# A change to a kernel

A Trainium2 kernel in Tile. Each change is traced through the code before it is run; then its result is given, and at the end why.

## The inputs

From the reference program:

~~~python
D_MODEL = 1024
BATCH = 1
SEQ = 2048
DEPTH = 1
D_MIX = D_MODEL
HEAD_DIM = 64
W_A = D_MIX // 4
W_B = D_MIX // 4
W_C = D_MIX - W_A - W_B
N_HEADS_A = W_A // HEAD_DIM
N_Q_HEADS = W_C // HEAD_DIM
GQA_GROUP = 4
N_KV_HEADS = N_Q_HEADS // GQA_GROUP
KV_W = N_KV_HEADS * HEAD_DIM
CHUNK = 128
CONV_WIDTH = 31
CONV_PAD = CONV_WIDTH // 2
WINDOW = 128
BLOCK = 128
N_BUCKETS = 32
MAX_DISTANCE = 128
LN_EPS = 1e-5
NEG_INF = -1e30
DEEPNORM_ALPHA = (2 * DEPTH) ** 0.25
DEEPNORM_BETA = (8 * DEPTH) ** -0.25
SPLITS = (W_A, W_A, W_A,
          W_B, W_B, W_B,
          W_C, KV_W, KV_W, W_C)
D_IN = 3 * W_A + 3 * W_B + 2 * W_C + 2 * KV_W
kernel_name = 'hybrid_gmlp_conformer_swa_deepnorm'
_drawn_inputs = setup_inputs
def setup_inputs(seed: int = 0) -> dict:
    key = jax.random.key(seed)
    ks = jax.random.split(key, 20)
    f32 = jnp.float32
    nrm = lambda k, shape: jax.random.normal(k, shape, f32)
    return {
        'x': nrm(ks[0], (BATCH, SEQ, D_MODEL)),
        'ln_in_g': 1.0 + 0.05 * nrm(ks[1], (D_MODEL,)),
        'ln_in_b': 0.02 * nrm(ks[2], (D_MODEL,)),
        'w_in': nrm(ks[3], (DEPTH, D_MODEL, D_IN)) * D_MODEL ** -0.5,
        'gmlp_ln_g': 1.0 + 0.05 * nrm(ks[4], (DEPTH, W_A)),
        'gmlp_ln_b': 0.02 * nrm(ks[5], (DEPTH, W_A)),
        'w_spatial': nrm(ks[6], (DEPTH, N_HEADS_A, CHUNK, CHUNK)) * CHUNK ** -0.5,
        'b_spatial': 1.0 + 0.1 * nrm(ks[7], (DEPTH, N_HEADS_A, CHUNK)),
        'conv_w': nrm(ks[8], (DEPTH, CONV_WIDTH, W_B)) * CONV_WIDTH ** -0.5,
        'conv_b': 0.02 * nrm(ks[9], (DEPTH, W_B)),
        'conv_ln_g': 1.0 + 0.05 * nrm(ks[10], (DEPTH, W_B)),
        'conv_ln_b': 0.02 * nrm(ks[11], (DEPTH, W_B)),
        'attn_sink': 0.5 * nrm(ks[12], (DEPTH, N_Q_HEADS)),
        'rel_bias': 0.5 * nrm(ks[13], (N_BUCKETS, N_Q_HEADS)),
        'w_out': nrm(ks[14], (DEPTH, D_MIX, D_MODEL)) * (D_MIX ** -0.5) * DEEPNORM_BETA,
        'post_ln_g': 1.0 + 0.05 * nrm(ks[15], (DEPTH, D_MODEL)),
        'post_ln_b': 0.02 * nrm(ks[16], (DEPTH, D_MODEL)),
    }
def setup_inputs(seed=0):
    import zlib
    import numpy as np
    out = dict(_drawn_inputs(seed))
    spreads = {}
    factors = {'gmlp_ln_g': 8.0,
     'gmlp_ln_b': 45.328,
     'b_spatial': 5.95,
     'conv_b': 8.0,
     'conv_ln_g': 8.0,
     'conv_ln_b': 43.067,
     'attn_sink': 64.0,
     'rel_bias': 5.396,
     'post_ln_b': 2.861}
    for name, (base, spread) in spreads.items():
        noise = np.random.default_rng([zlib.crc32(name.encode()), seed]).standard_normal(out[name].shape)
        drawn = base * np.exp(spread * noise) if base else spread * noise
        out[name] = __import__('jax').numpy.asarray(drawn.astype(out[name].dtype))
    for name, factor in factors.items():
        out[name] = (out[name] * factor).astype(out[name].dtype)
    return out
~~~

## The kernel

This version passes the check below.

~~~python
import numpy as np
import concourse.bass as bass
import concourse.tile as tile
from concourse import mybir
from concourse.masks import make_identity
F32 = mybir.dt.float32
F32R = mybir.dt.float32r
AF = mybir.ActivationFunctionType
ALU = mybir.AluOpType
PSUM = bass.MemoryType.PSUM
DRAM = bass.MemoryType.DRAM
P = 128
SEQ = 2048
D = 1024
NT = SEQ // P
NK = D // P
CH = 512
NC = SEQ // CH
TPC = CH // P
EPS = 1e-5
ALPHA = 2.0 ** 0.25
NEG = -1e30
KW = 31
PAD = 15
NH = 8
HD = 64
LOOK = 1
BUCKET_STARTS = (8, 12, 16, 23, 32, 46, 64, 91)
AU, AV, AG = 0, 256, 512
BA, BB, BG = 768, 1024, 1280
CQ, CK, CV, CG = 1536, 2048, 2176, 2304
def bucket_onehot():
    hot = np.zeros((33, 512), np.float32)
    for j in range(511):
        rel = j - 255
        n = abs(rel)
        b = n if n < 8 else 7 + sum(n >= s for s in BUCKET_STARTS)
        hot[b + (16 if rel > 0 else 0), j] = 1.0
        if n > 128:
            hot[32, j] = 1.0
    return hot
def trunk_kernel(
    tc, x, ln_in_g, ln_in_b, w_in, gmlp_ln_g, gmlp_ln_b, w_spatial, b_spatial,
    conv_w, conv_b, conv_ln_g, conv_ln_b, attn_sink, rel_bias, w_out,
    post_ln_g, post_ln_b, onehot, out,
):
    nc = tc.nc
    V, S, G, T, SY = nc.vector, nc.scalar, nc.gpsimd, nc.tensor, nc.sync
    xr = x[0]
    win = w_in[0].rearrange("(k p) e -> p k e", p=P)
    outr = out[0]
    def f32(ap):
        return ap.bitcast(F32)
    constp = tc.alloc_tile_pool(name="constp", bufs=1)
    dram = tc.alloc_tile_pool(name="dramp", bufs=1, space=DRAM)
    xhat_d = dram.tile([SEQ, D], F32, name="xhat_d")
    gv_d = dram.tile([SEQ, 256], F32, name="gv_d")
    spo_d = dram.tile([2, P, SEQ], F32, name="spo_d")
    yh_d = dram.tile([4, P, SEQ], F32, name="yh_d")
    yl_d = dram.tile([4, P, SEQ], F32, name="yl_d")
    qh_d = dram.tile([NH * HD, SEQ], F32, name="qh_d")
    ql_d = dram.tile([NH * HD, SEQ], F32, name="ql_d")
    kh_d = dram.tile([P, SEQ], F32, name="kh_d")
    kl_d = dram.tile([P, SEQ], F32, name="kl_d")
    v_d = dram.tile([NT, P, 2, 2, HD], F32, name="v_d")
    g_d = dram.tile([NH * HD, SEQ], F32, name="g_d")
    woh_d = dram.tile([P, 2, NK, CH], F32, name="woh_d")
    wol_d = dram.tile([P, 2, NK, CH], F32, name="wol_d")
    tb_d = dram.tile([NH, 512], F32, name="tb_d")
    rep_d = dram.tile([P, NH, 512], F32, name="rep_d")
    ident = constp.tile([P, P], F32, name="ident")
    make_identity(nc, ident)
    nhalf = constp.tile([P, 1], F32, name="nhalf")
    G.memset(nhalf, -0.5)
    xtp = tc.alloc_tile_pool(name="xtp", bufs=1)
    wsp = tc.alloc_tile_pool(name="wsp", bufs=3)
    p_ln = tc.alloc_tile_pool(name="p_ln", bufs=2, side="right", reuse_waits="tile")
    psp = tc.alloc_tile_pool(name="psp", bufs=2, space=PSUM)
    xc = [xtp.tile([P, 2, NK, CH], F32R, tag=f"xc{c}", name=f"xc{c}") for c in range(NC)]
    def rstd_of(pool, var, tag, scale=1.0):
        ve = pool.tile([P, 1], F32, tag=tag + "e", name=tag + "e", bufs=3)
        G.tensor_scalar(out=ve, in0=var, scalar1=scale, scalar2=EPS, op0=ALU.mult, op1=ALU.add)
        rs = pool.tile([P, 1], F32, tag=tag + "r", name=tag + "r", bufs=3)
        G.tensor_tensor(out=rs, in0=ve, in1=nhalf, op=ALU.pow)
        return rs
    def stats(pool, srcs, tag):
        st = pool.tile([P, len(srcs), 6], F32, tag=tag + "s", name=tag + "s", bufs=3)
        for j, s in enumerate(srcs):
            V.bn_stats(out=st[:, j, :], in_=s)
        mv = pool.tile([P, 2], F32, tag=tag + "m", name=tag + "m", bufs=3)
        V.bn_aggr(out=mv, in_=st)
        return mv
    def norm_affine(dst, src, mv, rs, g, b, op0=ALU.subtract):
        V.scalar_tensor_tensor(out=dst, in0=src, scalar=mv[:, 0:1], in1=g,
                               op0=op0, op1=ALU.mult)
        V.scalar_tensor_tensor(out=dst, in0=dst, scalar=rs, in1=b,
                               op0=ALU.mult, op1=ALU.add)
    def prep_w(col, name):
        raw = wsp.tile([P, NK, P], F32, tag="wraw", name="raw_" + name, bufs=1)
        SY.dma_start(raw, win[:, :, col:col + P])
        hi = wsp.tile([P, NK, P], F32R, tag="whi", name="hi_" + name)
        S.copy(hi, raw)
        lo = wsp.tile([P, NK, P], F32R, tag="wlo", name="lo_" + name)
        G.tensor_tensor(out=lo, in0=raw, in1=f32(hi), op=ALU.subtract)
        return hi, lo
    def feat(w, c, name, o=0, n=CH, tag="psD"):
        ps = psp.tile([P, n], F32, tag=tag, name="ft_" + name)
        hi, lo = w
        for k in range(NK):
            xh, xl = xc[c][:, 0, k, o:o + n], xc[c][:, 1, k, o:o + n]
            T.matmul(ps, hi[:, k, :], xh, start=(k == 0), stop=False)
            T.matmul(ps, hi[:, k, :], xl, start=False, stop=False)
            T.matmul(ps, lo[:, k, :], xh, start=False, stop=(k == NK - 1))
        return ps
    xts = {}
    def load_x(t, parts=1):
        xts[t] = p_ln.tile([P, D], F32, tag="x", name=f"x{t}", bufs=3)
        w = D // parts
        for j in range(parts):
            cs = slice(j * w, (j + 1) * w)
            SY.dma_start(xts[t][:, cs], xr[t * P:(t + 1) * P, cs])
    load_x(0, 2)
    grow = p_ln.tile([P, D], F32, name="grow", bufs=1)
    brow = p_ln.tile([P, D], F32, name="brow", bufs=1)
    SY.dma_start(grow, ln_in_g.partition_broadcast(P))
    SY.dma_start(brow, ln_in_b.partition_broadcast(P))
    avh = p_ln.tile([P, NK, 256], F32R, name="avh", bufs=1)
    avl = p_ln.tile([P, NK, 256], F32R, name="avl", bufs=1)
    def prep_av(j):
        if j == 0:
            raw = wsp.tile([P, NK // 2, 256], F32, tag="wraw", name="raw_av0", bufs=1)
        else:
            raw = p_ln.tile([P, NK // 2, 256], F32, tag="vt", name="raw_av1", bufs=1)
        SY.dma_start(raw, win[:, j * 4:(j + 1) * 4, AV:AV + 256])
        for o in range(0, 4, 2):
            ks = slice(j * 4 + o, j * 4 + o + 2)
            S.copy(avh[:, ks, :], raw[:, o:o + 2, :])
            G.tensor_tensor(out=avl[:, ks, :], in0=raw[:, o:o + 2, :], in1=f32(avh[:, ks, :]),
                            op=ALU.subtract)
    def ln_tile(t):
        xt = xts.pop(t)
        if t % 2 == 1 and 1 < t < 3 * TPC:
            junk = xc[NC - 1][:, 1, NK - 2:NK, :].rearrange("p k t -> p (k t)")
            sm = p_ln.tile([P, 2], F32, tag="xss2", name=f"sm{t}", bufs=3)
            S.activation(junk, xt, AF.Copy, accum_out=sm[:, 0:1])
            V.tensor_scalar(out=sm[:, 0:1], in0=sm[:, 0:1], scalar1=-1.0 / D, scalar2=None, op0=ALU.mult)
            S.activation(junk, xt, AF.Square, bias=sm[:, 0:1], accum_out=sm[:, 1:2])
            rs = rstd_of(p_ln, sm[:, 1:2], "xs", 1.0 / D)
            norm_affine(xt, xt, sm, rs, grow, brow, ALU.add)
        else:
            mv = stats(p_ln, [xt[:, 0:512], xt[:, 512:1024]], "xs")
            rs = rstd_of(p_ln, mv[:, 1:2], "xs")
            norm_affine(xt, xt, mv, rs, grow, brow)
        SY.dma_start(xhat_d[t * P:(t + 1) * P, :], xt)
        c, o = t // TPC, (t % TPC) * P
        for hf in range(2):
            ps = psp.tile([P, 4, P], F32, tag="psA", name=f"xT{t}_{hf}")
            for j in range(4):
                k = hf * 4 + j
                T.transpose(ps[:, j, :], xt[:, k * P:(k + 1) * P], ident)
            ks = slice(hf * 4, hf * 4 + 4)
            S.copy(xc[c][:, 0, ks, o:o + P], ps)
            V.tensor_tensor(out=xc[c][:, 1, ks, o:o + P], in0=ps,
                            in1=f32(xc[c][:, 0, ks, o:o + P]), op=ALU.subtract)
    def av_tile(t):
        c, o = t // TPC, (t % TPC) * P
        ps = psp.tile([P, 256], F32, tag="psB", name=f"av{t}")
        for k in range(NK):
            xh, xl = xc[c][:, 0, k, o:o + P], xc[c][:, 1, k, o:o + P]
            T.matmul(ps, xh, avh[:, k, :], start=(k == 0), stop=False)
            T.matmul(ps, xh, avl[:, k, :], start=False, stop=False)
            T.matmul(ps, xl, avh[:, k, :], start=False, stop=(k == NK - 1))
        gv = p_ln.tile([P, 256], F32, tag="gv", name=f"gv{t}")
        S.activation(gv, ps, AF.Gelu_apprx_tanh)
        SY.dma_start(gv_d[t * P:(t + 1) * P, :], gv)
    def split_store(ps, hd, ld, scale, pool, bufs, n=CH):
        hi = pool.tile([P, n], F32R, tag="shi", name="shi", bufs=bufs)
        lo = pool.tile([P, n], F32R, tag="slo", name="slo", bufs=bufs)
        if scale is None:
            S.copy(hi, ps)
            V.tensor_tensor(out=lo, in0=ps, in1=f32(hi), op=ALU.subtract)
        else:
            S.activation(hi, ps, AF.Copy, scale=scale)
            V.scalar_tensor_tensor(out=lo, in0=ps, scalar=scale, in1=f32(hi),
                                   op0=ALU.mult, op1=ALU.subtract)
        SY.dma_start(hd, f32(hi))
        SY.dma_start(ld, f32(lo))
    def keys(c, o, n):
        ps = feat(wck, c, f"ck{c}_{o}", o, n)
        ts = slice(c * CH + o, c * CH + o + n)
        split_store(ps, kh_d[:, ts], kl_d[:, ts], None, p_ln, 1, n)
    def values(c, o, n):
        ps = feat(wcv, c, f"cv{c}_{o}", o, n)
        nb = n // P
        tm = p_ln.tile([P, n], F32, tag="tmp", name=f"cvt{c}_{o}", bufs=1)
        S.copy(tm, ps)
        pt = psp.tile([P, nb, 2, HD], F32, tag="psE", name=f"cvT{c}_{o}")
        for j in range(nb):
            T.transpose(pt[:, j, :, :].rearrange("p a d -> p (a d)"), tm[:, j * P:(j + 1) * P], ident)
        vt = p_ln.tile([P, nb, 2, 2, HD], F32R, tag="vt", name=f"vt{c}_{o}", bufs=1)
        for j in range(nb):
            src = pt[:, j, :, :]
            S.copy(vt[:, j, :, 0, :], src)
            V.tensor_tensor(out=vt[:, j, :, 1, :], in0=src,
                            in1=f32(vt[:, j, :, 0, :]), op=ALU.subtract)
        b0 = c * TPC + o // P
        SY.dma_start(v_d[b0:b0 + nb].rearrange("b p a l d -> p b a l d"), f32(vt))
    load_x(1)
    prep_av(0)
    prep_av(1)
    load_x(2)
    wck = wcv = None
    for t in range(NT + LOOK):
        if t < NT:
            ln_tile(t)
            if t + 3 < NT:
                load_x(t + 3)
        if t == 0:
            wck = prep_w(CK, "ck")
        if t == 1:
            wcv = prep_w(CV, "cv")
        u = t - LOOK
        if u < 0:
            continue
        av_tile(u)
        if u == 2:
            keys(0, 0, 256)
        if u == 3:
            values(0, 0, 256)
        if u == 4:
            keys(0, 256, 256)
        if u == 5:
            values(0, 256, 256)
        if u >= 2 * TPC and u % TPC == 1:
            keys(u // TPC - 1, 0, CH)
        if u >= 2 * TPC and u % TPC == 3:
            values(u // TPC - 1, 0, CH)
    keys(NC - 1, 0, CH)
    values(NC - 1, 0, CH)
    plan = [(BB, "bb", 0), (BA, "ba", 0), (BB + P, "bb", 1), (BA + P, "ba", 1),
            (AU, "au", 0), (AG, "ag", 0), (AU + P, "au", 1), (AG + P, "ag", 1)]
    plan += [(CQ + a * P, "cq", a) for a in range(4)]
    plan += [(CG + a * P, "cg", a) for a in range(2)]
    plan += [(BG + a * P, "bg", a) for a in range(2)]
    plan += [(CG + a * P, "cg", a) for a in range(2, 4)]
    wts = {}
    def want(n):
        if n < len(plan) and n not in wts:
            wts[n] = prep_w(plan[n][0], f"f{n}")
    want(0)
    p_ln.release()
    pm = tc.alloc_tile_pool(name="pm", bufs=2, side="right", reuse_waits="tile")
    hot = pm.tile([33, 512], F32, tag="shi", name="hot")
    SY.dma_start(hot, onehot)
    rb = pm.tile([33, NH], F32, name="rb", bufs=1)
    SY.dma_start(rb[0:32, :], rel_bias)
    V.memset(rb[32:33, :], NEG)
    ps = psp.tile([NH, 512], F32, tag="psE", name="ps_tb")
    T.matmul(ps, rb, hot, start=True, stop=True)
    tb = pm.tile([NH, 512], F32, tag="slo", name="tb")
    S.copy(tb, ps)
    SY.dma_start(tb_d, tb)
    SY.dma_start(rep_d, tb_d.partition_broadcast(P))
    cw = pm.tile([P, 2, KW + 1], F32, name="cw", bufs=1)
    cpar = pm.tile([P, 3, 2], F32, name="cpar", bufs=1)
    def prep_conv():
        cwr = pm.tile([KW, 256], F32, tag="cn", name="cwr")
        SY.dma_start(cwr, conv_w[0])
        for j, src in enumerate((conv_b, conv_ln_g, conv_ln_b)):
            SY.dma_start(cpar[:, j, :], src[0].rearrange("(a p) -> p a", p=P))
        ps = psp.tile([P, 2, KW + 1], F32, tag="psE", name="ps_cw")
        for a in range(2):
            T.transpose(ps[:, a, 0:KW], cwr[:, a * P:(a + 1) * P], ident[0:KW, 0:KW])
        V.tensor_copy(cw[:, :, 0:KW], ps[:, :, 0:KW])
    glu, acc, ybt = [], [], []
    sparena = pm.tile([P, SEQ], F32R, tag="acc", name="sparena")
    wth, wtl = sparena[:, 0:512], sparena[:, 512:1024]
    bsp, one = sparena[0:33, 1024:1536], sparena[0:33, 1536:1664]
    vgb = pm.tile([P, 2, 256], F32, tag="ug", name="vgb")
    def prep_spatial():
        SY.dma_start(vgb[:, 0, :], gmlp_ln_g[0].partition_broadcast(P))
        SY.dma_start(vgb[:, 1, :], gmlp_ln_b[0].partition_broadcast(P))
        wsr = pm.tile([P, 4, P], F32, tag="tmp", name="wsr")
        SY.dma_start(wsr, w_spatial[0].rearrange("h i j -> i h j"))
        bsr = pm.tile([1, 512], F32, tag="tmp", name="bsr")
        SY.dma_start(bsr, b_spatial.rearrange("o h i -> o (h i)"))
        V.memset(f32(bsp), 0.0)
        V.memset(f32(one), 1.0)
        V.tensor_copy(bsp[0:1, :], bsr)
        V.tensor_tensor(out=bsp[32:33, :], in0=bsr, in1=f32(bsp[0:1, :]), op=ALU.subtract)
        ps = psp.tile([P, 4 * P], F32, tag="psE", name="ps_wt")
        for h in range(4):
            T.transpose(ps[:, h * P:(h + 1) * P], wsr[:, h, :], ident)
        S.copy(wth, ps)
        V.tensor_tensor(out=wtl, in0=ps, in1=f32(wth), op=ALU.subtract)
    vsp = {}
    def vln_tile(t):
        gv = pm.tile([P, 256], F32, tag="cn", name=f"gw{t}")
        SY.dma_start(gv, gv_d[t * P:(t + 1) * P, :])
        mv = stats(pm, [gv], "ns")
        rs = rstd_of(pm, mv[:, 1:2], "ns")
        norm_affine(gv, gv, mv, rs, vgb[:, 0, :], vgb[:, 1, :])
        vh = pm.tile([P, 256], F32R, tag="shi", name=f"vh{t}")
        S.copy(vh, gv)
        vl = pm.tile([P, 256], F32R, tag="slo", name=f"vl{t}")
        V.tensor_tensor(out=vl, in0=gv, in1=f32(vh), op=ALU.subtract)
        vsp[t] = (vh, vl)
    def spatial_tile(t):
        vh, vl = vsp.pop(t)
        ps = psp.tile([P, 2, 2, P], F32, tag="psE", name=f"sp{t}")
        T.matmul(ps.rearrange("p a b i -> p (a b i)"), one, bsp, start=True, stop=False)
        for a in range(2):
            o2 = ps[:, a, :, :].rearrange("p b i -> p (b i)")
            fs = slice(a * P, (a + 1) * P)
            cs = slice(a * 256, (a + 1) * 256)
            T.matmul(o2, vh[:, fs], wth[:, cs], start=False, stop=False)
            T.matmul(o2, vh[:, fs], wtl[:, cs], start=False, stop=False)
            T.matmul(o2, vl[:, fs], wth[:, cs], start=False, stop=(a == 1))
        so = pm.tile([P, 2, P], F32, tag="tmp", name=f"so{t}")
        for b in range(2):
            S.copy(so[b * 64:(b + 1) * 64, :, :], ps[b * 64:(b + 1) * 64, :, b, :])
        SY.dma_start(spo_d[:, :, t * P:(t + 1) * P].rearrange("a f i -> f a i"), so)
    def conv_ops():
        for a in range(2):
            acc.append(pm.tile([P, SEQ], F32, tag="acc", name=f"acc{a}"))
            V.tensor_scalar(out=acc[a], in0=glu[a][:, 0:SEQ], scalar1=cw[:, a, 0:1],
                            scalar2=cpar[:, 0, a:a + 1], op0=ALU.mult, op1=ALU.add)
            yield
            for k in range(1, KW):
                V.scalar_tensor_tensor(out=acc[a], in0=glu[a][:, k:k + SEQ],
                                       scalar=cw[:, a, k:k + 1], in1=acc[a],
                                       op0=ALU.mult, op1=ALU.add)
                yield
    conv = conv_ops()
    avail = [0]
    def conv_step(n):
        for _ in range(n):
            if avail[0] <= 0:
                return
            avail[0] -= 1
            next(conv)
    cns = {}
    pbs = {}
    def conv_ln_tile(t):
        ps = psp.tile([P, 256], F32, tag="psA", name=f"cl{t}")
        for a in range(2):
            T.transpose(ps[:, a * P:(a + 1) * P], acc[a][:, t * P:(t + 1) * P], ident)
        mv = stats(pm, [ps], "ns")
        rs = rstd_of(pm, mv[:, 1:2], "ns")
        cn = pm.tile([P, 256], F32, tag="cn", name=f"cn{t}")
        V.tensor_scalar(out=cn, in0=ps, scalar1=mv[:, 0:1], scalar2=rs,
                        op0=ALU.subtract, op1=ALU.mult)
        cns[t] = cn
    def conv_back(t):
        if not ybt:
            for a in range(2):
                ybt.append(pm.tile([P, SEQ + 2 * PAD + 2], F32, tag="glu", name=f"yb{a}"))
        c, j = t // TPC, t % TPC
        if j == 0:
            pbs[c] = [psp.tile([P, CH], F32, tag="psB", name=f"cb{c}_{a}") for a in range(2)]
        cn = cns.pop(t)
        for a in range(2):
            T.transpose(pbs[c][a][:, j * P:(j + 1) * P], cn[:, a * P:(a + 1) * P], ident)
        if j == TPC - 1:
            for a in range(2):
                S.activation(ybt[a][:, c * CH:(c + 1) * CH], pbs[c][a], AF.Silu,
                             bias=cpar[:, 2, a:a + 1], scale=cpar[:, 1, a:a + 1])
    def store_y(ft, c, y):
        hi = pm.tile([P, CH], F32R, tag="shi", name="shi")
        lo = pm.tile([P, CH], F32R, tag="slo", name="slo")
        S.copy(hi, y)
        G.tensor_tensor(out=lo, in0=y, in1=f32(hi), op=ALU.subtract)
        SY.dma_start(yh_d[ft, :, c * CH:(c + 1) * CH], f32(hi))
        SY.dma_start(yl_d[ft, :, c * CH:(c + 1) * CH], f32(lo))
    ug = {}
    def evac(kind, a, c, ps):
        cs = slice(c * CH, (c + 1) * CH)
        ps_cs = slice(PAD + c * CH, PAD + (c + 1) * CH)
        if kind == "bb":
            if c == 0:
                g_ = pm.tile([P, SEQ + 2 * PAD + 2], F32, tag="glu", name=f"glu{a}")
                V.memset(g_[:, 0:PAD], 0.0)
                V.memset(g_[:, PAD + SEQ:SEQ + 2 * PAD], 0.0)
                glu.append(g_)
            S.activation(glu[a][:, ps_cs], ps, AF.Sigmoid)
        elif kind == "ba":
            V.tensor_tensor(out=glu[a][:, ps_cs], in0=ps, in1=glu[a][:, ps_cs], op=ALU.mult)
            if c == NC - 1:
                avail[0] += KW
        elif kind == "au":
            sp = pm.tile([P, CH], F32, tag="ug", name=f"ug{a}_{c}")
            SY.dma_start(sp, spo_d[a, :, cs])
            tm = pm.tile([P, CH], F32, tag="tmp", name=f"gu{a}_{c}")
            S.activation(tm, ps, AF.Gelu_apprx_tanh)
            G.tensor_tensor(out=sp, in0=sp, in1=tm, op=ALU.mult)
            ug[a, c] = sp
        elif kind == "cq":
            fs = slice(a * P, (a + 1) * P)
            split_store(ps, qh_d[fs, cs], ql_d[fs, cs], HD ** -0.5, pm, 2)
        else:
            tm = pm.tile([P, CH], F32, tag="tmp", name=f"{kind}{a}_{c}")
            S.activation(tm, ps, AF.Silu)
            if kind == "ag":
                G.tensor_tensor(out=tm, in0=tm, in1=ug.pop((a, c)), op=ALU.mult)
                store_y(a, c, tm)
            elif kind == "bg":
                G.tensor_tensor(out=tm, in0=tm, in1=ybt[a][:, cs], op=ALU.mult)
                store_y(2 + a, c, tm)
            else:
                SY.dma_start(g_d[a * P:(a + 1) * P, cs], tm)
    kt = []
    def load_k():
        for j, src in ((0, kh_d), (1, kl_d)):
            for kv in range(2):
                tkt = pm.tile([P, SEQ], F32R, tag="glu" if kv == 0 else "acc", name=f"k{j}{kv}")
                for o in range(2):
                    SY.dma_start(f32(tkt[o * HD:(o + 1) * HD, :]), src[kv * HD:(kv + 1) * HD, :])
                kt.append(tkt)
    ar = {}
    sink = constp.tile([P, NH], F32, name="sink")
    SY.dma_start(sink, attn_sink[0].partition_broadcast(P))
    NS = 12
    def open_f32():
        t = xtp.tile([P, 2 * NK * CH], F32, tag="xc0", name="arena0")
        ar["bias"] = t[:, 0:NH * 384].rearrange("p (h k) -> p h k", h=NH)
        ar["s"] = [t[:, (NH + j) * 384:(NH + j + 1) * 384] for j in range(NS)]
        o0 = (NH + NS) * 384
        ar["o"] = t[:, o0:o0 + 512]
        skew = bass.AP(rep_d.tensor, rep_d.offset + 127,
                       [[NH * 512 - 1, P], [512, NH], [1, 3 * P]])
        SY.dma_start(ar["bias"], skew)
    def open_f32r():
        t = xtp.tile([P, 2 * NK * CH], F32R, tag="xc1", name="arena1")
        ar["ph"] = [t[:, j * 512:(j + 1) * 512] for j in range(4)]
        ar["pl"] = [t[:, (4 + j) * 512:(5 + j) * 512] for j in range(4)]
        ar["oh"] = [t[:, (8 + j) * 512:(9 + j) * 512] for j in range(2)]
        ar["ol"] = [t[:, (10 + j) * 512:(11 + j) * 512] for j in range(2)]
        ar["v"] = [t[:, 6144 + j * 256:6144 + (j + 1) * 256].rearrange("p (a d) -> p a d", a=2)
                   for j in range(8)]
    def split_wo(k, hf):
        cs = slice(hf * CH, (hf + 1) * CH)
        raw = pm.tile([P, CH], F32, tag="ug", name=f"wor{k}_{hf}")
        if k < 4:
            SY.dma_start(raw, w_out[0, k * P:(k + 1) * P, cs])
        else:
            r0 = 512 + (k - 4) * HD
            for a in range(2):
                SY.dma_start(raw[a * HD:(a + 1) * HD, :],
                             w_out[0, r0 + a * 256:r0 + a * 256 + HD, cs])
        hi = pm.tile([P, CH], F32R, tag="shi", name=f"woh{k}_{hf}")
        lo = pm.tile([P, CH], F32R, tag="slo", name=f"wol{k}_{hf}")
        S.copy(hi, raw)
        G.tensor_tensor(out=lo, in0=raw, in1=f32(hi), op=ALU.subtract)
        SY.dma_start(woh_d[:, hf, k, :], f32(hi))
        SY.dma_start(wol_d[:, hf, k, :], f32(lo))
    def open_wo(hf):
        t = xtp.tile([P, 2, NK, CH], F32R, tag=f"xc{2 + hf}", name=f"wo{hf}")
        ar["wo", hf] = t
        for k in range(0, NK, 2):
            for j, src in enumerate((woh_d, wol_d)):
                SY.dma_start(f32(t[:, j, k:k + 2, :]), src[:, hf, k:k + 2, :])
    def load_rows():
        ar["pg"] = wsp.tile([P, D], F32, tag="wraw", name="pg", bufs=1)
        ar["pb"] = wsp.tile([P, D], F32, tag="whi", name="pb")
        SY.dma_start(ar["pg"], post_ln_g[0].partition_broadcast(P))
        SY.dma_start(ar["pb"], post_ln_b[0].partition_broadcast(P))
    def load_v(i):
        SY.dma_start(f32(ar["v"][i % 8]), v_d[i].rearrange("p a l d -> p a (l d)"))
    def rng(i):
        return max(i - 1, 0), min(i + 2, NT)
    st = {}
    cnt = {"s": 0, "p": 0}
    def start_block(i):
        q = wsp.tile([P, NH, P], F32R, tag="whi", name=f"q{i}")
        cs = slice(i * P, (i + 1) * P)
        SY.dma_start(f32(q[0:HD]), qh_d.rearrange("(h d) t -> d h t", d=HD)[:, :, cs])
        SY.dma_start(f32(q[HD:P]), ql_d.rearrange("(h d) t -> d h t", d=HD)[:, :, cs])
        d = {"q": q, "p": [], "pt": {}}
        for nm in "megl":
            d[nm] = pm.tile([P, NH], F32, tag="sm" + nm, name=f"sm{nm}{i}")
        st[i] = d
    def load_mix(i):
        cs = slice(i * P, (i + 1) * P)
        yh = pm.tile([P, 4, P], F32R, tag="shi", name=f"yh{i}")
        yl = pm.tile([P, 4, P], F32R, tag="slo", name=f"yl{i}")
        SY.dma_start(f32(yh), yh_d[:, :, cs].rearrange("k p t -> p k t"))
        SY.dma_start(f32(yl), yl_d[:, :, cs].rearrange("k p t -> p k t"))
        gt = pm.tile([P, 4, P], F32, tag="tmp", name=f"gt{i}")
        gr = g_d.rearrange("(a r d) t -> a d r t", a=2, d=HD)
        for a in range(2):
            SY.dma_start(gt[a * HD:(a + 1) * HD], gr[a, :, :, cs])
        r = wsp.tile([P, D], F32, tag="wlo", name=f"r{i}")
        SY.dma_start(r, xhat_d[cs, :])
        st[i]["mix"] = (yh, yl, gt, r)
    def scores(i, h):
        d = st[i]
        lo, hi = rng(i)
        n = (hi - lo) * P
        k0 = (lo - (i - 1)) * P
        ps = psp.tile([P, 3 * P], F32, tag="psD", name=f"s{i}_{h}")
        kv = h // 4
        for j in range(2):
            T.matmul(ps[:, 0:n], d["q"][:, h, :], kt[j * 2 + kv][:, lo * P:hi * P],
                     start=(j == 0), stop=(j == 1))
        s = ar["s"][cnt["s"] % NS]
        cnt["s"] += 1
        V.tensor_tensor_reduce(out=s[:, 0:n], in0=ps[:, 0:n], in1=ar["bias"][:, h, k0:k0 + n],
                               scale=1.0, scalar=-3e38, op0=ALU.add, op1=ALU.max,
                               accum_out=d["m"][:, h:h + 1])
        d["p"].append(s)
        d["n"] = n
    def softmax(i, hs):
        d = st[i]
        sl = slice(hs[0], hs[-1] + 1)
        V.tensor_tensor(out=d["m"][:, sl], in0=d["m"][:, sl], in1=sink[:, sl], op=ALU.max)
        V.tensor_tensor(out=d["e"][:, sl], in0=sink[:, sl], in1=d["m"][:, sl], op=ALU.subtract)
        V.tensor_scalar(out=d["g"][:, sl], in0=d["m"][:, sl], scalar1=-1.0, scalar2=None, op0=ALU.mult)
        n = d["n"]
        S.activation(d["e"][:, sl], d["e"][:, sl], AF.Exp)
        for h in hs:
            S.activation(d["p"][h][:, 0:n], d["p"][h][:, 0:n], AF.Exp,
                         bias=d["g"][:, h:h + 1], accum_out=d["l"][:, h:h + 1])
        V.tensor_tensor(out=d["l"][:, sl], in0=d["l"][:, sl], in1=d["e"][:, sl], op=ALU.add)
        V.reciprocal(d["l"][:, sl], d["l"][:, sl])
        for h in hs:
            (V if i < 3 else G).tensor_scalar(out=d["p"][h][:, 0:n], in0=d["p"][h][:, 0:n],
                            scalar1=d["l"][:, h:h + 1], scalar2=1.0, op0=ALU.mult, op1=ALU.mult)
    def ptrans(i, kv, b):
        d = st[i]
        ps = psp.tile([P, 4, P], F32, tag="psA", name=f"pt{i}_{kv}_{b}")
        for r in range(4):
            T.transpose(ps[:, r, :], d["p"][kv * 4 + r][:, b * P:(b + 1) * P], ident)
        ph, pl = ar["ph"][cnt["p"] % 4], ar["pl"][cnt["p"] % 4]
        cnt["p"] += 1
        pf = ps.rearrange("p r t -> p (r t)")
        S.copy(ph, pf)
        V.tensor_tensor(out=pl, in0=pf, in1=f32(ph), op=ALU.subtract)
        d["pt"][kv, b] = (ph, pl)
    def pv(i, kv, b):
        d = st[i]
        lo, hi = rng(i)
        nb = hi - lo
        if b == 0:
            d["pv", kv] = psp.tile([P, 4 * P], F32, tag="psB", name=f"pv{i}_{kv}")
        ps = d["pv", kv]
        ph, pl = d["pt"].pop((kv, b))
        vt = ar["v"][(lo + b) % 8][:, kv, :]
        T.matmul(ps, vt, ph, start=(b == 0), stop=False)
        T.matmul(ps, vt, pl, start=False, stop=(b == nb - 1))
        if b == nb - 1:
            bot = pm.tile([HD, 4 * P], F32, tag="ug", name=f"bot{i}_{kv}")
            S.copy(bot, ps[HD:P, :])
            V.tensor_tensor(out=ar["o"][kv * HD:(kv + 1) * HD, :], in0=ps[0:HD, :], in1=bot, op=ALU.add)
    def gate(i):
        d = st[i]
        o = ar["o"]
        oh, ol = ar["oh"][i % 2], ar["ol"][i % 2]
        G.tensor_tensor(out=o, in0=o, in1=d["mix"][2].rearrange("p r t -> p (r t)"), op=ALU.mult)
        S.copy(oh, o)
        G.tensor_tensor(out=ol, in0=o, in1=f32(oh), op=ALU.subtract)
    def oproj(i, hf, k):
        d = st[i]
        if k == 0:
            d["out", hf] = psp.tile([P, CH], F32, tag="psE", name=f"out{i}_{hf}")
        ps = d["out", hf]
        yh, yl, gt, r = d["mix"]
        ks = slice((k - 4) * P, (k - 3) * P)
        hi = yh[:, k, :] if k < 4 else ar["oh"][i % 2][:, ks]
        lo = yl[:, k, :] if k < 4 else ar["ol"][i % 2][:, ks]
        cs = slice(hf * CH, (hf + 1) * CH)
        wh, wl = ar["wo", hf][:, 0, k, :], ar["wo", hf][:, 1, k, :]
        T.matmul(ps, hi, wh, start=(k == 0), stop=False)
        T.matmul(ps, hi, wl, start=False, stop=False)
        T.matmul(ps, lo, wh, start=False, stop=(k == NK - 1))
        if k == NK - 1:
            V.scalar_tensor_tensor(out=r[:, cs], in0=r[:, cs], scalar=ALPHA, in1=ps,
                                   op0=ALU.mult, op1=ALU.add)
    def finish(i):
        r = st[i]["mix"][3]
        mv = stats(pm, [r[:, 0:512], r[:, 512:1024]], "ns")
        rs = rstd_of(pm, mv[:, 1:2], "ns")
        if i == NT - 1:
            for hf in range(2):
                cs = slice(hf * CH, (hf + 1) * CH)
                norm_affine(r[:, cs], r[:, cs], mv, rs, ar["pg"][:, cs], ar["pb"][:, cs])
                SY.dma_start(outr[i * P:(i + 1) * P, cs], r[:, cs])
        else:
            V.tensor_scalar(out=r, in0=r, scalar1=mv[:, 0:1], scalar2=rs,
                            op0=ALU.subtract, op1=ALU.mult)
            G.tensor_tensor(out=r, in0=r, in1=ar["pg"], op=ALU.mult)
            G.tensor_tensor(out=r, in0=r, in1=ar["pb"], op=ALU.add)
            SY.dma_start(outr[i * P:(i + 1) * P, :], r)
        del st[i]
    def slot(i, h):
        a, b, c = i, i - 1, i - 2
        if h == 0:
            if a < NT:
                start_block(a)
                if a >= 1 and a + 1 < NT:
                    load_v(a + 1)
            if 0 <= b < NT:
                load_mix(b)
        groups = []
        if 0 <= b < NT:
            lo, hi = rng(b)
            groups = [(kv, j) for kv in range(2) for j in range(hi - lo)]
        if a < NT:
            scores(a, h)
            if h % 4 == 3:
                softmax(a, list(range(h - 3, h + 1)))
        if h < len(groups):
            ptrans(b, *groups[h])
        if 2 <= h < len(groups) + 2:
            pv(b, *groups[h - 2])
        if 0 <= c < NT:
            k = (h // 4) * 4 + (h % 2) * 2
            oproj(c, (h // 2) % 2, k)
            oproj(c, (h // 2) % 2, k + 1)
        if h == NH - 1:
            if 0 <= b < NT:
                gate(b)
            if 0 <= c < NT:
                finish(c)
    hooks = {}
    def at(s, fn, *args):
        hooks.setdefault(s, []).append((fn, args))
    steps = []
    for n in range(4):
        steps += [(n, c) for c in range(NC)]
    for n in (4, 6):
        for c in range(NC):
            steps += [(n, c), (n + 1, c)]
    for n in range(8, 16):
        steps += [(n, c) for c in range(NC)]
    tail0 = len(steps)
    for c in range(NC):
        steps += [(16, c), (17, c)]
    at(0, prep_conv)
    for t in range(NT):
        at(t, vln_tile, t)
        at(t + 1, spatial_tile, t)
    cl0 = 46
    for t in range(NT):
        at(cl0 + t // 2, conv_ln_tile, t)
        at(cl0 + t // 2 + 1, conv_back, t)
    for j in range(16):
        at(33 + j, split_wo, j % 8, j // 8)
    prep_spatial()
    taps = 0.0
    for s, (n, c) in enumerate(steps):
        want(n)
        if c == 0:
            want(n + 1)
        if c == 1:
            want(n + 2)
        kind = plan[n][1]
        ps = feat(wts[n], c, f"{n}_{c}", tag="psE" if kind in ("cq", "cg") and s % 2 else "psD")
        evac(kind, plan[n][2], c, ps)
        if s == cl0 - 1:
            conv_step(2 * KW)
        elif s >= 8:
            taps += 1.25 if s < 17 else 1.75
            conv_step(int(taps))
            taps -= int(taps)
        for fn, args in sorted(hooks.get(s, []), key=lambda e: e[0] is vln_tile or e[0] is conv_ln_tile):
            fn(*args)
        r = s - tail0
        if r == 0:
            load_k()
        if r == 1:
            open_f32()
        if r == 3:
            open_f32r()
            load_v(0)
            load_v(1)
        if r == 5:
            open_wo(0)
        if r in (3, 4):
            for h in range(4 * (r - 3), 4 * (r - 2)):
                slot(0, h)
        if r in (5, 6, 7):
            for h in range((r - 5) * 8 // 3, (r - 4) * 8 // 3):
                slot(1, h)
    open_wo(1)
    load_rows()
    for i in range(2, NT + 2):
        for h in range(NH):
            slot(i, h)
    psp.release()
    pm.release()
    wsp.release()
    xtp.release()
    dram.release()
    constp.release()
_INS = ['x', 'ln_in_g', 'ln_in_b', 'w_in', 'gmlp_ln_g', 'gmlp_ln_b', 'w_spatial', 'b_spatial',
        'conv_w', 'conv_b', 'conv_ln_g', 'conv_ln_b', 'attn_sink', 'rel_bias', 'w_out',
        'post_ln_g', 'post_ln_b']
_OUTS = [((1, SEQ, D), 'float32')]
def kernel(**inputs):
    import numpy as _np
    import concourse.bacc as _bacc
    import concourse.tile as _tile
    from concourse import mybir as _mybir
    from concourse.bass_utils import run_bass_kernel_spmd as _run
    nc = _bacc.Bacc("TRN2", target_bir_lowering=False, num_devices=1)
    arrays, args = {}, []
    for name in _INS + ['onehot']:
        a = bucket_onehot() if name == 'onehot' else _np.ascontiguousarray(inputs[name])
        arrays[f"in_{name}_dram"] = a
        args.append(nc.dram_tensor(f"in_{name}_dram", a.shape, _mybir.dt.from_np(a.dtype), kind="ExternalInput").ap())
    for i, (shape, dtype) in enumerate(_OUTS):
        dt = _mybir.dt.from_np(_np.dtype(dtype))
        args.append(nc.dram_tensor(f"out_{i}_dram", shape, dt, kind="ExternalOutput").ap())
    with _tile.TileContext(nc) as tc:
        trunk_kernel(tc, *args)
    r = _run(nc, [arrays], core_ids=[0])
    got = tuple(r.results[0][f"out_{i}_dram"] for i in range(len(_OUTS)))
    return got[0]
~~~

## The check

Each version is built for the chip and then run in the instruction-level simulator with its race detector on. The run must end, and the outputs must be finite and agree with the reference within bounds. A version can fail by a data race, a semaphore race, a deadlock, NaN or inf, wrong values, a read of memory that it has not written, or a refusal by the build. The simulator fills memory that was never written with NaN and refuses most reads of bytes that still belong to an earlier tile. Tile gives a tile its slot at its first write; tiles of one tag take their slots in the order in which the code first writes them, while other ready work may be reordered; a deadlock over slots is found when the kernel is built.

## Change 1, to the kernel above

~~~diff
--- before.py
+++ after.py
@@ -55,7 +55,7 @@
     dram = tc.alloc_tile_pool(name="dramp", bufs=1, space=DRAM)
     xhat_d = dram.tile([SEQ, D], F32, name="xhat_d")
     gv_d = dram.tile([SEQ, 256], F32, name="gv_d")
-    spo_d = dram.tile([2, P, SEQ], F32, name="spo_d")
+    spo_d = dram.tile([SEQ, 256], F32, name="spo_d")
     yh_d = dram.tile([4, P, SEQ], F32, name="yh_d")
     yl_d = dram.tile([4, P, SEQ], F32, name="yl_d")
     qh_d = dram.tile([NH * HD, SEQ], F32, name="qh_d")
@@ -72,6 +72,8 @@
     make_identity(nc, ident)
     nhalf = constp.tile([P, 1], F32, name="nhalf")
     G.memset(nhalf, -0.5)
+    warm = constp.tile([P, 1], F32, name="warm")
+    S.activation(warm, nhalf, AF.Gelu_apprx_tanh)
     xtp = tc.alloc_tile_pool(name="xtp", bufs=1)
     wsp = tc.alloc_tile_pool(name="wsp", bufs=3)
     p_ln = tc.alloc_tile_pool(name="p_ln", bufs=2, side="right", reuse_waits="tile")
@@ -84,7 +86,7 @@
         G.tensor_tensor(out=rs, in0=ve, in1=nhalf, op=ALU.pow)
         return rs
     def stats(pool, srcs, tag):
-        st = pool.tile([P, len(srcs), 6], F32, tag=tag + "s", name=tag + "s", bufs=3)
+        st = pool.tile([P, len(srcs), 6], F32, tag=tag + "s", name=tag + "s", bufs=2)
         for j, s in enumerate(srcs):
             V.bn_stats(out=st[:, j, :], in_=s)
         mv = pool.tile([P, 2], F32, tag=tag + "m", name=tag + "m", bufs=3)
@@ -207,12 +209,13 @@
         SY.dma_start(v_d[b0:b0 + nb].rearrange("b p a l d -> p b a l d"), f32(vt))
     load_x(1)
     prep_av(0)
-    prep_av(1)
-    load_x(2)
     wck = wcv = None
     for t in range(NT + LOOK):
         if t < NT:
             ln_tile(t)
+            if t == 0:
+                prep_av(1)
+                load_x(2)
             if t + 3 < NT:
                 load_x(t + 3)
         if t == 0:
@@ -275,19 +278,14 @@
     glu, acc, ybt = [], [], []
     sparena = pm.tile([P, SEQ], F32R, tag="acc", name="sparena")
     wth, wtl = sparena[:, 0:512], sparena[:, 512:1024]
-    bsp, one = sparena[0:33, 1024:1536], sparena[0:33, 1536:1664]
+    bsp = pm.tile([P, 4], F32, name="bsp", bufs=1)
     vgb = pm.tile([P, 2, 256], F32, tag="ug", name="vgb")
     def prep_spatial():
         SY.dma_start(vgb[:, 0, :], gmlp_ln_g[0].partition_broadcast(P))
         SY.dma_start(vgb[:, 1, :], gmlp_ln_b[0].partition_broadcast(P))
         wsr = pm.tile([P, 4, P], F32, tag="tmp", name="wsr")
         SY.dma_start(wsr, w_spatial[0].rearrange("h i j -> i h j"))
-        bsr = pm.tile([1, 512], F32, tag="tmp", name="bsr")
-        SY.dma_start(bsr, b_spatial.rearrange("o h i -> o (h i)"))
-        V.memset(f32(bsp), 0.0)
-        V.memset(f32(one), 1.0)
-        V.tensor_copy(bsp[0:1, :], bsr)
-        V.tensor_tensor(out=bsp[32:33, :], in0=bsr, in1=f32(bsp[0:1, :]), op=ALU.subtract)
+        SY.dma_start(bsp, b_spatial[0].rearrange("h i -> i h"))
         ps = psp.tile([P, 4 * P], F32, tag="psE", name="ps_wt")
         for h in range(4):
             T.transpose(ps[:, h * P:(h + 1) * P], wsr[:, h, :], ident)
@@ -300,26 +298,28 @@
         mv = stats(pm, [gv], "ns")
         rs = rstd_of(pm, mv[:, 1:2], "ns")
         norm_affine(gv, gv, mv, rs, vgb[:, 0, :], vgb[:, 1, :])
-        vh = pm.tile([P, 256], F32R, tag="shi", name=f"vh{t}")
-        S.copy(vh, gv)
-        vl = pm.tile([P, 256], F32R, tag="slo", name=f"vl{t}")
-        V.tensor_tensor(out=vl, in0=gv, in1=f32(vh), op=ALU.subtract)
-        vsp[t] = (vh, vl)
-    def spatial_tile(t):
-        vh, vl = vsp.pop(t)
-        ps = psp.tile([P, 2, 2, P], F32, tag="psE", name=f"sp{t}")
-        T.matmul(ps.rearrange("p a b i -> p (a b i)"), one, bsp, start=True, stop=False)
-        for a in range(2):
-            o2 = ps[:, a, :, :].rearrange("p b i -> p (b i)")
-            fs = slice(a * P, (a + 1) * P)
-            cs = slice(a * 256, (a + 1) * 256)
-            T.matmul(o2, vh[:, fs], wth[:, cs], start=False, stop=False)
-            T.matmul(o2, vh[:, fs], wtl[:, cs], start=False, stop=False)
-            T.matmul(o2, vl[:, fs], wth[:, cs], start=False, stop=(a == 1))
-        so = pm.tile([P, 2, P], F32, tag="tmp", name=f"so{t}")
-        for b in range(2):
-            S.copy(so[b * 64:(b + 1) * 64, :, :], ps[b * 64:(b + 1) * 64, :, b, :])
-        SY.dma_start(spo_d[:, :, t * P:(t + 1) * P].rearrange("a f i -> f a i"), so)
+        g, j = t // TPC, t % TPC
+        if j == 0:
+            vsp[g] = (wsp.tile([P, TPC, 256], F32R, tag="whi", name=f"vh{g}"),
+                      wsp.tile([P, TPC, 256], F32R, tag="wlo", name=f"vl{g}"))
+        vh, vl = vsp[g]
+        S.copy(vh[:, j, :], gv)
+        V.tensor_tensor(out=vl[:, j, :], in0=gv, in1=f32(vh[:, j, :]), op=ALU.subtract)
+    def spatial(g):
+        vh, vl = vsp.pop(g)
+        so = [pm.tile([P, 2, 256], F32, tag="tmp", name=f"so{g}_{j}") for j in range(2)]
+        for h in range(4):
+            ps = psp.tile([P, TPC, HD], F32, tag="psE", name=f"sp{g}_{h}")
+            fs = slice(h * HD, (h + 1) * HD)
+            cs = slice(h * P, (h + 1) * P)
+            T.matmul(ps, wth[:, cs], vh[:, :, fs], start=True, stop=False)
+            T.matmul(ps, wth[:, cs], vl[:, :, fs], start=False, stop=False)
+            T.matmul(ps, wtl[:, cs], vh[:, :, fs], start=False, stop=True)
+            for j in range(2):
+                S.activation(so[j][:, :, fs], ps[:, 2 * j:2 * j + 2, :], AF.Identity, bias=bsp[:, h:h + 1])
+        for j in range(2):
+            r0 = (g * TPC + 2 * j) * P
+            SY.dma_start(spo_d[r0:r0 + 2 * P, :].rearrange("(c p) f -> p c f", p=P), so[j])
     def conv_ops():
         for a in range(2):
             acc.append(pm.tile([P, SEQ], F32, tag="acc", name=f"acc{a}"))
@@ -373,6 +373,14 @@
         SY.dma_start(yh_d[ft, :, c * CH:(c + 1) * CH], f32(hi))
         SY.dma_start(yl_d[ft, :, c * CH:(c + 1) * CH], f32(lo))
     ug = {}
+    spt = {}
+    def mixed(a, c):
+        sp = pm.tile([P, TPC, P], F32, tag="ug", name=f"spo{a}_{c}")
+        SY.dma_start(sp, spo_d[c * CH:(c + 1) * CH, a * P:(a + 1) * P].rearrange("(b p) f -> p b f", p=P))
+        pt = psp.tile([P, CH], F32, tag="psA", name=f"spT{a}_{c}")
+        for j in range(TPC):
+            T.transpose(pt[:, j * P:(j + 1) * P], sp[:, j, :], ident)
+        spt[a, c] = pt
     def evac(kind, a, c, ps):
         cs = slice(c * CH, (c + 1) * CH)
         ps_cs = slice(PAD + c * CH, PAD + (c + 1) * CH)
@@ -388,12 +396,11 @@
             if c == NC - 1:
                 avail[0] += KW
         elif kind == "au":
-            sp = pm.tile([P, CH], F32, tag="ug", name=f"ug{a}_{c}")
-            SY.dma_start(sp, spo_d[a, :, cs])
             tm = pm.tile([P, CH], F32, tag="tmp", name=f"gu{a}_{c}")
             S.activation(tm, ps, AF.Gelu_apprx_tanh)
-            G.tensor_tensor(out=sp, in0=sp, in1=tm, op=ALU.mult)
-            ug[a, c] = sp
+            pt = spt.pop((a, c))
+            V.tensor_tensor(out=tm, in0=pt, in1=tm, op=ALU.mult)
+            ug[a, c] = tm
         elif kind == "cq":
             fs = slice(a * P, (a + 1) * P)
             split_store(ps, qh_d[fs, cs], ql_d[fs, cs], HD ** -0.5, pm, 2)
@@ -401,8 +408,9 @@
             tm = pm.tile([P, CH], F32, tag="tmp", name=f"{kind}{a}_{c}")
             S.activation(tm, ps, AF.Silu)
             if kind == "ag":
-                G.tensor_tensor(out=tm, in0=tm, in1=ug.pop((a, c)), op=ALU.mult)
-                store_y(a, c, tm)
+                up = ug.pop((a, c))
+                G.tensor_tensor(out=up, in0=tm, in1=up, op=ALU.mult)
+                store_y(a, c, up)
             elif kind == "bg":
                 G.tensor_tensor(out=tm, in0=tm, in1=ybt[a][:, cs], op=ALU.mult)
                 store_y(2 + a, c, tm)
@@ -638,7 +646,8 @@
     at(0, prep_conv)
     for t in range(NT):
         at(t, vln_tile, t)
-        at(t + 1, spatial_tile, t)
+    for g in range(NC):
+        at(g * TPC + 4, spatial, g)
     cl0 = 46
     for t in range(NT):
         at(cl0 + t // 2, conv_ln_tile, t)
@@ -654,6 +663,8 @@
         if c == 1:
             want(n + 2)
         kind = plan[n][1]
+        if kind == "au":
+            mixed(plan[n][2], c)
         ps = feat(wts[n], c, f"{n}_{c}", tag="psE" if kind in ("cq", "cg") and s % 2 else "psD")
         evac(kind, plan[n][2], c, ps)
         if s == cl0 - 1:
~~~

### Trace

**Step 1. Hunks in order.**
- `spo_d` changes from `[2, P, SEQ]` to `[SEQ, 256]` in DRAM.
- `warm` is a new `[P, 1]` constant tile with a Gelu activation from `nhalf`.
- The `stats` tile `st` goes from 3 slots to 2.
- `prep_av(1)` and `load_x(2)` move after `ln_tile(0)`. Tags: `vt`, `x`.
- `bsp` becomes a `[P, 4]` tile. `one` and `bsr` go.
- `vln_tile` writes grouped `vh`/`vl` in wsp tags `whi`/`wlo` (3 slots). `spatial(g)` replaces `spatial_tile`, with two `so` tiles in `tmp` and four psums in `psE`.
- `mixed(a, c)` is new: tag `ug`, bank tag `psA`, dict `spt`.
- The `au` branch keeps its `tmp` tile in `ug[a, c]`. The `ag` branch multiplies into that tile and stores it.
- Hooks: `at(g * TPC + 4, spatial, g)`. `mixed` is called before `feat` for `au`.

**Step 2. Warm and stats.** `G.memset(nhalf, -0.5)` precedes the read, so `warm` has a written source. Nothing reads `warm`. With `bufs=2`, each `st` is consumed by `V.bn_aggr(out=mv, in_=st)` before another call asks for a slot, so at most one needs to be live.

**Step 3. Moved loads.** `x` has 3 slots: x0, x1, then x2 and x3 after `ln_tile(0)`. x3 waits for x0, whose last readers are the store and the transposes inside `ln_tile(0)`. `avh`/`avl` blocks 4 to 7 are first read in `av_tile(0)`, at t=1, after `prep_av(1)` at t=0. The `vt` tile `raw_av1` is released long before `values(0, 0, 256)`. `wck` takes `wraw` after `raw_av0`. No open wait there.

**Step 4. Spatial arithmetic.** For head h, `wth[:, cs]` holds w transposed, [j, i]; `vh[:, :, fs]` is [j, 4 chunks, 64]. The output is [i, chunk, 64], 256 fp32 = 1 KiB, within one bank. The bias is per output partition i, and `bsp[:, h:h + 1]` holds b[h, i]. Both ScalarE reads and SBUF writes are legal. `mixed` transposes [token, feature] blocks to [feature, token], matching `ps` in `au`. The VectorE multiply has one PSUM input, `pt`, as the PSUM rules require. Rows: g=3, j=1 gives r0 = 14*128 = 1792 to 2047, in bounds. The values agree.

**Step 5. Does sharing `whi` stall?** First writes in code order: w0, w1, vh0 (step 0), w2 (step 1), vh1 (step 4), w3 (step 5). w2 waits for w0, freed by the matmuls of step 3; those need only `psD` evacuations, which may run ahead. vh1 waits for `spatial(0)`, placed before it because the sort puts `vln_tile` last. w3 waits for w1, free after step 7. At step 12 vh3 takes vh2's place; at step 13 w5 waits for w3, free after step 15. At step 17 w6 needs vh3 free, which needs `spatial(3)` of step 16. On this tag alone no cycle appears, but w6 depends on `spatial(3)` finishing.

**Step 6. `tmp` in early groups.** The pm default is 2 slots. `wsr` uses one and is freed by its transposes. At step 4 `spatial(0)` takes so0_0 and so0_1. For h=0 the two activations write both; the `psE` slot then frees, and h=1, 2, 3 follow. Both leave by DMA. Steps 8 and 12 repeat this. During steps 0 to 15 the kinds are `bb` and `ba`, which use no `tmp`, so two slots suffice.

**Step 7. `tmp` at step 16.** `steps` has 16 entries for n = 0..3, so step 16 is (4, 0), kind `au`, and step 17 is (5, 0), kind `ag`. Group 3 has hook 3*4+4 = 16. Can both `so3` tiles find slots? At step 16, before the hooks, `evac` runs:
`S.activation(tm, ps, AF.Gelu_apprx_tanh)` and then `ug[a, c] = tm`.
Call that tile gu0_0. Its last accessors are in step 17: `G.tensor_tensor(out=up, in0=tm, in1=up, op=ALU.mult)` and the reads of `y` in `store_y`. The old `au` kept a tile of tag `ug` instead, and its `tmp` tile died inside the step.

First writes of `tmp` from here, in code order: gu0_0, so3_0, so3_1, ag0_0.
- gu0_0 takes slot A once so2's store is done.
- so3_0 takes slot B by the h=0, j=0 activation.
- so3_1 needs A or B by the h=0, j=1 activation.

**Step 8. Can A come free?** gu0_0 ends only after the `ag` multiply, which reads ag0_0. ag0_0 is a `tmp` tile first written after so3_1 and needs a slot as well. A is therefore waiting behind so3_1.

**Step 9. Can B come free?** so3_0 ends after its DMA, which needs all four head slices. The `psE` tag has 2 slots. sp3_0 is still to be read by the j=1 activation into so3_1, so it stays. sp3_1 takes the second slot and also has an unserved j=1 read. sp3_2 gets no bank, so heads 2 and 3 of so3_0 are never written. The DMA sits behind them, and B stays held.

**Step 10. Does reordering escape?** Other ready work may pass, but tiles of one tag keep code order: ag0_0 cannot overtake so3_1, and so3_0 cannot come before gu0_0. Even if ag0_0 could pass, both slots are occupied by gu0_0 and so3_0. The cycle does not depend on timing.

**Step 11. Remaining places.** `mixed(0, 0)` reads rows 0 to 511, stored by `spatial(0)` at step 4. The `ug` tag's `vgb` ends with `vln_tile(15)` at step 15, before it blocks more than one slot. `psA` has no other user in steps 16 to 31, so `pt` finds a bank. Later pairs, steps 18 on, hold one `au` and one `ag` tile, exactly 2. Only step 16 puts three live demands on `tmp`. SBUF growth is one tiny `bsp` and `warm`, while one `st` slot goes.

**Step 12. Weighing.** Operands, indices and values hold. The fault is the slot cycle at step 16: gu0_0 held over `spatial(3)`, with so3_0 and so3_1 needing two slots together. It is certain on every schedule and would be met while the kernel is built, before any simulated value exists. The forecast is a deadlock over the slots of tag `tmp`.

Verdict before the run: it deadlocks (chance of passing: 4 in 100).

### Result

The version deadlocked.

~~~text
DeadlockException: Deadlock detected!
Tile arena1_4420 (needed by I-4421, InstDMACopy from kernel.py::476) is waiting for a slot of tag 'xc1' of pool 'xtp' (bufs=1); all of that tag's slots are held by xc1_97.
Tile arena0_4362 (needed by I-4363, InstDMACopy from kernel.py::439) is waiting for a slot of tag 'xc0' of pool 'xtp' (bufs=1); all of that tag's slots are held by xc0_96.
Tile raw_f7_2345 (needed by I-2346, InstDMACopy from kernel.py::102) is waiting for a slot of tag 'wraw' of pool 'wsp' (bufs=1); all of that tag's slots are held by raw_f6_2267.
Tile hi_f6_2269 (needed by I-2270, InstTensorCopy from kernel.py::104) is waiting for a slot of tag 'whi' of pool 'wsp' (bufs=3); all of that tag's slots are held by hi_f4_1874, hi_f5_2075, vh3_2069.
Tile sp3_2_2253 (needed by I-2254, InstMatmult from kernel.py::315) is waiting for a slot of tag 'psE' of pool 'psp' (bufs=2); all of that tag's slots are held by sp3_0_2241, sp3_1_2247.
Tile acc1_2725 (needed by I-2726, InstTensorScalarPtr from kernel.py::326) is waiting for a slot of tag 'acc' of pool 'pm' (bufs=2); all of that tag's slots are held by acc0_1826, sparena_1398.
Tile so3_1_2240 (needed by I-2246, InstActivation from kernel.py::319) is waiting for a slot of tag 'tmp' of pool 'pm' (bufs=2); all of that tag's slots are held by gu0_0_2235, so3_0_2239.
Tile ft_5_1_2351 (needed by I-2352, InstMatmult from kernel.py::113) is waiting for a slot of tag 'psD' of pool 'psp' (bufs=2); all of that tag's slots are held by ft_4_1_2316, ft_5_0_2273.
If the tiles on a line above must be live at the same time, raise bufs= for their tag or give some of them another tag.
  line 725, in kernel: with _tile.TileContext(nc) as tc:
~~~

## Trying a fix

Steps 7 to 9 of the trace found this fault: gu0_0_2235 and so3_0_2239 fill tag 'tmp' (bufs=2), so3_1_2240 waits there, and sp3_2_2253 waits behind sp3_0_2241 and sp3_1_2247. The tile that outlives its step needs another tag; the old `au` used `ug`.

~~~diff
--- before.py
+++ after.py
@@ -397,5 +397,5 @@
                 avail[0] += KW
         elif kind == "au":
-            tm = pm.tile([P, CH], F32, tag="tmp", name=f"gu{a}_{c}")
+            tm = pm.tile([P, CH], F32, tag="ug", name=f"gu{a}_{c}")
             S.activation(tm, ps, AF.Gelu_apprx_tanh)
             pt = spt.pop((a, c))
~~~

At step 16 `tmp` then holds only so3_0 and so3_1, and ag0_0 follows their stores. In `ug` the order is vgb, spo0_0, gu0_0, spo0_1: vgb ends at step 15, each spo tile at its transposes, each gu tile one step later, so two slots suffice. `split_wo` starts at step 33, after the last pair. The tile size is that of the tag, so no space is added. A fault later in the schedule that this one hid remains the main risk. Chance of passing: 88 in 100.

The patched version passed the check.

The run confirms that the two slots of `ug` carry both the `spo` and the `gu` tiles, and that no later fault shows; the patched version was not run on a chip. The patch cures the fault for the check and keeps the whole change. It gives up slack in `ug`, where a `spo` reload now shares slots with kept results.

## Why change 1 failed

The deciding rule is in the check's text: a tag's tiles get their slots in the code order of their first writes, and `tmp` has 2. Before the change the kept `au` result lay in `ug`, the `tmp` tile beside it died inside its step, and each `spatial_tile` wrote only one `tmp` tile, so these lines never needed a third slot.

On a chip. The build stops while the instructions are being ordered, so no program exists and nothing reaches a chip.

The trace in hindsight. Steps 7 to 10 decided it, and they hold: the kept `au` tile, the two `so` tiles needed together, and the exhausted `psE` slots. Step 5 had foreseen that w6 would wait behind vh3. The passing run settles that the check accepts the patched version with the head-wise bias, the transposed reload, the moved loads and the 2-slot `stats` tile in place.

To carry over. When a change makes a tile outlive its step, or makes a step need more tiles of one tag at once, list every tile of that tag first written before the last reader of the longest-lived one, hooks run after `evac` included, and count those that must be live together against `bufs`.
